# A change to a kernel

A Trainium2 kernel in raw Bass. Each change is traced through the code before it is run; then its result is given, and at the end why.

## The inputs

From the reference program:

~~~python
D_MODEL = 1024
BATCH = 1
SEQ = 256
DEPTH = 2
GRID_W = 64
HEAD_DIM = 128
ATTN_WIDTH = D_MODEL
N_HEADS = ATTN_WIDTH // HEAD_DIM
N_KV_HEADS = 2
GROUP = N_HEADS // N_KV_HEADS
KV_WIDTH = N_KV_HEADS * HEAD_DIM
Q_BLOCK = 128
ROPE_THETA = 10000.0
ROPE_HALF = HEAD_DIM // 2
POOL_WINDOWS = (2, 4, 8, 16)
N_POOL_GROUPS = 4
POOL_WIDTH = D_MODEL // 2
POOL_GROUP_DIM = POOL_WIDTH // N_POOL_GROUPS
IN_COLS = ATTN_WIDTH + 2 * KV_WIDTH + POOL_WIDTH + 2 * D_MODEL
N_PEER_HEADS = 8
PEER_QUERY_DIM = 512
SUBKEY_DIM = PEER_QUERY_DIM // 2
N_KEYS = 128
N_EXPERTS = N_KEYS * N_KEYS
PEER_TOPK = 16
TOKEN_BLOCK = 128
N_ADA = 6
EPS = 1e-6
DEPTH_2 = 4
N_MIXERS = 3
HEAD_DIM_2 = 64
ROT_DIM = HEAD_DIM_2 // 4
ROPE_THETA_2 = 500000.0
NORM_EPS = 1e-6
D_FF = 4 * D_MODEL
DIFF_HEADS = D_MODEL // (2 * HEAD_DIM_2)
DIFF_QK_WIDTH = DIFF_HEADS * 2 * HEAD_DIM_2
DIFF_V_DIM = 2 * HEAD_DIM_2
DIFF_IN = 2 * DIFF_QK_WIDTH + DIFF_HEADS * DIFF_V_DIM
DENSE_Q_BLOCK = 128
MOBA_TOPK = 3
def setup_inputs(seed=0):
    out = dict(first_inputs(seed))
    for name, value in second_inputs(seed + 1).items():
        if name != "x":
            out[name + "_2"] = value
    return out
def setup_inputs(seed=0):
    import zlib
    import numpy as np
    out = dict(_drawn_inputs(seed))
    spreads = {}
    factors = {'q_norm_w': 8.0,
     'k_norm_w': 8.0,
     'pool_scale': 2.972,
     'mlp_norm_g_2': 3.204,
     'diff_lam_q2_2': 4.059,
     'diff_subln_g_2': 3.852,
     'swa_b_in_2': 25.668,
     'swa_sinks_2': 18.377,
     'final_norm_g_2': 7.86}
    for name, (base, spread) in spreads.items():
        noise = np.random.default_rng([zlib.crc32(name.encode()), seed]).standard_normal(out[name].shape)
        drawn = base * np.exp(spread * noise) if base else spread * noise
        out[name] = __import__('jax').numpy.asarray(drawn.astype(out[name].dtype))
    for name, factor in factors.items():
        out[name] = (out[name] * factor).astype(out[name].dtype)
    return out
~~~

## The kernel

This version passes the check below. Parts that the changes do not touch are left out, as marked.

~~~python
from contextlib import ExitStack
import concourse.bass as bass
import numpy as np
from concourse import mybir
F32 = mybir.dt.float32
F32R = mybir.dt.float32r
I32 = mybir.dt.int32
U32 = mybir.dt.uint32
ALU = mybir.AluOpType
ACT = mybir.ActivationFunctionType
AX = mybir.AxisListType.X
P = 128
D = 1024
S = 256
NT = S // P
KC = D // P
UC = 512
RING = 4
RING2 = 2
NPC = 4
DEPTH = 2
EPS = 1e-6
N_ADA = 6
HD1 = 128
NQ1, NKV1 = 8, 2
NPG = 4
PH = 8
NKEY = 128
NEXP = NKEY * NKEY
TOPK = 16
# ... lines 31 to 39 stand in the diff
D_FF = 4096
SWA_IN = 1280
IN_UNITS = [(n * UC, UC) for n in range(6)]
SWA_UNITS = [(D, 256), (0, UC), (UC, 256), (UC + 256, 256)]
POOL_WINDOWS = (2, 4, 8, 16)
CONSTS = [("ident", 128), ("cos", 128), ("sin", 128), ("zero", 512), ("causal", 512),
          ("band", 512), ("pool", 2048), ("inv", 8), ("iota", 16),
          ("m32", 128), ("g16", 16), ("m8", 128)]
COFF = {}
CW = 0
for _n, _w in CONSTS:
    COFF[_n] = (CW, CW + _w)
    CW += _w
CRES = COFF["m8"][0]
def const_table():
    t = np.zeros((P, CW), np.float32)
    def put(name, a):
        lo, hi = COFF[name]
        t[:, lo:hi] = a.reshape(P, hi - lo)
    put("ident", np.eye(P, dtype=np.float32))
    tok = np.arange(S)
    inv1 = (1.0 / (np.float32(10000.0) ** (np.arange(0, 64, 2, dtype=np.float32) / np.float32(64)))).astype(np.float32)
    ang = np.stack([(tok // 64).astype(np.float32)[:, None] * inv1,
# ... lines 63 to 124 left out
        self.pn = 0
        self.slot = [0] * ring
    def next_slot(self):
        s = self.unit % self.ring
        self.unit += 1
        self.slot[s] += 1
        return s, 16 * self.slot[s]
FIRST_UNITS = ([(("ada", 4), 2), (("in", 1), 1), (("ada", 5), 3), (("in", 2), 0), (("ada", 6), 2),
                (("in", 3), 1), (("ada", 7), 3), (("in", 4), 0), (("in", 5), 1), (("ada", 8), 2), (("in", 6), 0),
                (("ada", 9), 3), (("in", 7), 1)])
LATER_UNITS = [(("o", 0), 0), (("o", 1), 1), (("w", 0), 2), (("w", 1), 3)]
NMIX = 4
DENSE_AT = {2: 1, 3: 2, 4: 3}
SOON_AT = {1: 1, 2: 2, 3: 3}
SWA_HIGH_AT = {13: 0, 15: 1, 16: 2, 17: 3}
SPREAD_AT = {3: 1, 6: 2, 9: 3}
O_HIGH_AT = {5: 0, 7: 1, 9: 2, 12: 3}
SUMS = [("ada", n) for n in range(4, 12)]
QUARTERS = 4 * (2 + NMIX)
LATE_BUF = [0, 1, 2, 3, 4, 5, 0, 1, 2, 3, 4, 5, 1, 3, 0, 2, 1, 3, 0, 2, 1, 3, 4, 5]
LATE_BEFORE = [max([i for i in range(j) if LATE_BUF[i] == LATE_BUF[j]], default=None) for j in range(QUARTERS)]
LATE_LANDED = [16 * LATE_BUF[:j + 1].count(LATE_BUF[j]) for j in range(QUARTERS)]
CHUNKS = [(0, 0), (1, 0), (0, 1), (1, 1)] + [(h, t) for h in range(2, PH) for t in range(NT)]
# ... lines 148 to 154 stand in the diff
    for u, slot in FIRST_UNITS + LATER_UNITS:
        n[slot] += 1
        at[u] = (slot, 16 * n[slot])
    return at
UNIT_AT = unit_table()
FIRST_ADA = [("ada", n) for n in range(4, 10)]
INS1 = ["x", "c", "ada_w", "ada_b", "norm_mix_w", "w_in", "q_norm_w", "k_norm_w", "w_attn_o",
        "pool_mix_w", "pool_scale", "w_pool_o", "w_out", "norm_ffn_w", "w_query", "sub_keys",
        "expert_u", "expert_v", "final_norm_w"]
INS2 = ["positions_2", "attn_norm_g_2", "mlp_norm_g_2", "diff_w_in_2", "diff_w_out_2",
        "diff_lam_q1_2", "diff_lam_k1_2", "diff_lam_q2_2", "diff_lam_k2_2", "diff_subln_g_2",
        "moba_w_in_2", "moba_w_out_2", "swa_w_in_2", "swa_b_in_2", "swa_sinks_2", "swa_w_out_2",
        "mlp_w_up_2", "mlp_w_down_2", "final_norm_g_2"]
def program(nc, T, out):
    with ExitStack() as ctx:
        def sb(name, shape, dt=F32):
            return ctx.enter_context(nc.sbuf_tensor(name, shape, dt))
        def sem(name):
            return ctx.enter_context(nc.semaphore(name))
        ctx.enter_context(nc.allow_non_contiguous_dma(reason="small parameter vectors"))
        const = sb("const", [P, CRES])
        def cst(name):
            lo, hi = COFF[name]
# ... lines 178 to 190 left out
        vbuf = sb("vbuf", [P, GB, D])
# ... lines 192 to 209 left out
        vals = sb("vals", [P, 2, TOPK])
        idxu = sb("idxu", [P, 2, TOPK], U32)
        idxf = sb("idxf", [P, 2, TOPK])
        posu = sb("posu", [P, 3, TOPK], U32)
        posfl = sb("posfl", [P, 4, TOPK])
        base_f = sb("base_f", [P, 1])
        tops = sb("tops", [P, 4, TOPK])
        nmx = sb("nmx", [P, 4, 1])
        smax = sb("score_max", [P, 2, NT])
        eidx = sb("eidx", [P, 4, TOPK], U32)
        hdot = sb("hdot", [P, 4, TOPK])
        gel = sb("gel", [P, 4, TOPK])
        eg = sb("eg", [P, 4, TOPK])
        ers = sb("ers", [P, 4, 2])
        actw = sb("actw", [P, 4, TOPK])
        lin = ctx.enter_context(nc.psum_tensor("lin", [P, 4, 512], F32))
        psT = ctx.enter_context(nc.psum_tensor("psT", [P, 2, 512], F32))
        psS = ctx.enter_context(nc.psum_tensor("psS", [P, 2, 512], F32))
        ubuf = proj[:, :, :].rearrange("p t (b d) -> p (t b) d", d=D)
        poolw = vbuf[:, 0:4, :]
        qkT = vbuf[:, 4:8, :].rearrange("p b (h s) -> p (b h) s", s=S)
# ... lines 231 to 235 left out
        x_row = psT[:, :, :].rearrange("p b n -> p (b n)")
# ... lines 237 to 239 left out
        wst = rowb[:, 0, :].rearrange("p (b g c) -> p b g c", b=2, g=TOPK)
        rows2 = wrow[:, 2, :]
        expert_gain = tokb[:, 1, :]
        small = pT[:, 1, :, :].rearrange("p a s -> p (a s)")
        rep_i = small[:, 0:2 * P].rearrange("p (b n) -> p b n", b=2)
        rep_w = small[:, 2 * P:3 * P]
        eidxT = small[:, 3 * P:3 * P + 4 * TOPK].bitcast(U32).rearrange("p (b n) -> p b n", b=4)
        ring3 = ring[:, 3, :, :].rearrange("p k n -> p (k n)")
        ring2 = ring[:, 2, 2:8, :].rearrange("p k n -> p (k n)")
        pr1 = pr[:, :, :, :].rearrange("p a b s -> p (a b s)")
        sm1 = sm[:, 1, :, :].rearrange("p t s -> p (t s)")
        esum = hdot[:, :, :].rearrange("p a (b t) -> p (a b) t", t=NT)
        rsum = gel[:, :, :].rearrange("p a (b t) -> p (a b) t", t=NT)
        esink = actw[:, :, :].rearrange("p a (b t) -> p (a b) t", t=NT)
        nsink = eg[:, 0, :]
        one_col = tops[:, 0, 0:1]
        def pair_exp(i, t):
            if i // 2 % 2 == 0:
                return rope_t[:, 2 * (i % 2) + t, :]
            return proj[:, i % 2, 3072 + t * S:3072 + (t + 1) * S]
        def tr_bank(b):
            return (psT, psS)[b // 4 % 2][:, b // 2 % 2, :]
        def gqa_bank(b):
# ... lines 263 to 276 stand in the diff
        def query_weights(h):
            return ring[:, query_slot(h), :, :] if h else query0
        def idx_at(cb):
            return psS[:, 0, 32 * (cb % 2):32 * (cb % 2) + TOPK]
        def w_at(cb):
            return psS[:, 0, 32 * (cb % 2) + 16:32 * (cb % 2) + 32]
        mixw = sm[:, 0, :, :].rearrange("p t s -> p (t s)").rearrange("p (g n) -> p g n", g=NPG)
        ones = prow[:, :]
        late_at = [proj[:, b % 2, (b // 2) * 2 * UC:(b // 2 + 1) * 2 * UC].rearrange("p (k n) -> p k n", n=UC) for b in range(4)]
        late_at += [cst("pool")[:, b * 2 * UC:(b + 1) * 2 * UC].rearrange("p (k n) -> p k n", n=UC) for b in range(2)]
        mix_sums = modc[:, 0:4 * NMIX]
        mix_acc = [cst("causal"), cst("band"), pr[:, 0, :, :].rearrange("p a b -> p (a b)"), rope_t[:, :, :].rearrange("p a n -> p (a n)")[:, UC:2 * UC]]
        ada_acc = rope_t[:, :, :].rearrange("p (a b) n -> p a (b n)", a=2)
        sc2 = xn[:, :, :].rearrange("p t (b n) -> p (t b) n", n=256)
        bias_row = vbuf[:, 0:2, :].rearrange("p a d -> p (a d)")
        def split_tensor(name, shape, at):
            return nc.alloc_sbuf_tensor_at(name, shape, F32R, offset=at)
        ws = split_tensor("weights_split", [P, NPC, 2, D], ring_at + 2 * 4 * KC * UC)
        xh = split_tensor("xT_high", [P, KC, S], xT_at)
        xl = split_tensor("xT_low", [P, KC, S], vbuf_at + 2 * 4 * D)
        xl1 = split_tensor("first_xT_low", [P, KC, S], tokb_at)
        a_s = split_tensor("act_split", [P, 2, 2, 4 * S], proj_at)
        def raw_unit(slot):
            if slot < 2:
                return ring[:, slot, :, :].rearrange("p k n -> p (k n)")
            return vbuf[:, 4 * slot - 8:4 * slot - 4, :].rearrange("p b d -> p (b d)")
# ... lines 303 to 305 left out
        def square_scrap(i):
            if i < 8:
                return xn[:, 1, i * P:(i + 1) * P]
            return pr1[:, (i - 8) * P:(i - 7) * P] if i < 16 else sm1[:, (i - 16) * P:(i - 15) * P]
# ... lines 310 to 355 left out
        sc_used = sem("scores_copied")
        sm_max = sem("score_max_ready")
        ex_done = sem("exp_done")
        pn_done = sem("probs_ready")
        pt_copied = sem("probs_transposed_copied")
        pt_done = sem("probs_transposed")
        pv_done = sem("heads_done")
        pv_used = sem("heads_copied")
        pl_mm = sem("pool_matmuls")
        pl_cp = sem("pool_copied")
        tok_ready = sem("attention_rows_ready")
        merged_ready = sem("merged_ready")
        x0_ready = sem("first_tile_x_ready")
        rec0_ready = sem("first_tile_reciprocal")
        rstd0_ready = sem("first_tile_rstd")
        ps0_done = sem("first_tile_scores_done")
        ps0_used = sem("first_tile_scores_copied")
        sk_ld = [sem(f"sub_keys_loaded{i}") for i in range(2)]
        sk_done = sem("sub_keys_transposed")
        sk_used = sem("sub_keys_copied")
        q_done = sem("peer_query_done")
        q_used = sem("peer_query_copied")
# ... lines 378 to 385 stand in the diff
        in0_ld = [sem(f"first_unit_quarter_loaded{i}") for i in range(NPC)]
        x_done = sem("x_half_done")
        last_sum = sem("last_expert_sum_done")
        s_rows = sem("last_layers_rows_loaded")
        s_fin = sem("expert_norm_weight_loaded")
        s_late = sem("late_rows_loaded")
        ri_ready = sem("indices_spread")
        it_done = sem("indices_by_pair_done")
        it_used = sem("indices_by_pair_copied")
        rw_ready = sem("weights_spread")
        wt_done = sem("weights_by_pair_done")
        wst_ready = sem("expert_weight_columns_ready")
        xr_ready = sem("token_rows_in_psum")
        h_ready = sem("expert_dots_ready")
        gate_ready = sem("router_exp_ready")
        gelu_ready = sem("gelu_ready")
        rl_done = sem("relu_done")
        a_done = sem("mlp_act_ready")
        hi_ready = sem("piece_high_ready")
        lo_ready = sem("piece_low_ready")
        pc_used = sem("piece_used")
        xh_ready = sem("xT_high_ready")
# ... lines 408 to 425 left out
        cleared = [ld, sk_ld, late_ld, q_ld, [late_read, mix_acc_ready, mix_done, gates_read, q0_ld, s_par, s_wide, s_poolw, x_ready, n_sq, n_rec, n_rstd,
# ... lines 427 to 430 left out
                   idx_ready, u_free, v_free, h_ready, xr_ready, gate_ready, gelu_ready,
# ... lines 432 to 444 left out
        def _(sp):
# ... lines 446 to 481 left out
            for l in range(DEPTH):
# ... lines 483 to 530 left out
                        src = cols_of(T["ada_w"][l], (10 + n) * UC, UC) if n < 2 else cols_of(T["ada_w"][l + 1], (n - 2) * UC, UC)
                        sp.dma_start(late_at[LATE_BUF[j]], src[:, k:k + 2, :]).then_inc(late_ld[LATE_BUF[j]], 16)
                sp.wait_ge(tr_used, 4 + 5)
                late_quarters(0, 1)
                sp.wait_ge(pv_done, GQA.nout)
                late_quarters(2, 3, 4, 5)
                keys_load(0)
                late_quarters(6, 7)
                query_load(0)
                keys_load(1)
                late_quarters(*range(8, 16), 22, 23, 16, 17)
                sp.wait_ge(s_ada, SUM_AT["ada", 11] + 1)
                sp.dma_start(m8[:, :], T["consts"][:, CRES:CW]).then_inc(s_m8, 16)
                late_quarters(18, 19, 20, 21)
                sp.wait_ge(lin_done, 8 + 7)
                query_load(1)
                sp.wait_ge(lin_done, 8 + 10)
                query_load(2)
                sp.wait_ge(lin_done, 8 + 11)
                keys_load(2)
                for h in range(3, PH):
                    sp.wait_ge(q_done, 2 * h - 2)
                    query_load(h)
# ... lines 554 to 560 stand in the diff
                for group in cleared:
                    for s in group:
                        sp.sem_clear(s)
# ... lines 564 to 571 stand in the diff
                        sp.dma_start(cst(name), T["consts"][:, COFF[name][0]:COFF[name][1]]).then_inc(s_masks, 16)
                    sp.dma_start(expert_gain, T["final_norm_w"].rearrange("(a d) -> a d", a=1).to_broadcast([P, D])).then_inc(s_fin, 16)
            C = Counts(RING2)
            C.slot[0] = -1
            for i, m in enumerate(MIXERS2):
                slot = i // 3
                if m is DIFF:
                    if slot:
                        sp.wait_ge(lam_x, 1)
                    for v, name in enumerate(("q1", "k1", "q2", "k2")):
                        sp.dma_start(lamv[:, v, :], T[f"diff_lam_{name}_2"][slot:slot + 1, :].to_broadcast([P, HD2])).then_inc(lam_e, 16)
                w_in, w_o, units = {0: (T["diff_w_in_2"], T["diff_w_out_2"], IN_UNITS),
                                    1: (T["moba_w_in_2"], T["moba_w_out_2"], IN_UNITS),
                                    2: (T["swa_w_in_2"], T["swa_w_out_2"], SWA_UNITS)}[i % 3]
                def unit2(src, kc=KC, cols=UC):
                    slot, _ = C.next_slot()
                    if C.unit > RING2:
                        sp.wait_ge(lo_ready, NPC * (C.unit - RING2))
                    dst = ring[:, slot, :, :].rearrange("p k n -> p (k n)")[:, 0:kc * cols]
                    sp.dma_start(dst.rearrange("p (k n) -> p k n", k=kc), src).then_inc(ld[slot], 16)
                for n, (lo, cols) in enumerate(units):
                    if i == 0 and n == 0:
                        C.next_slot()
# ... lines 595 to 621 left out
        def _(pe):
# ... lines 623 to 677 left out
            def three(out_ap, lhs, rhs, first, last):
                pe.matmul(out_ap, lhs[0], rhs[0], start=first, stop=False, skip_group_check=True)
                pe.matmul(out_ap, lhs[1], rhs[0], start=False, stop=False, skip_group_check=True)
                return pe.matmul(out_ap, lhs[0], rhs[1], start=False, stop=last, skip_group_check=True)
# ... lines 682 to 781 left out
            for l in range(DEPTH):
# ... lines 783 to 910 left out
                            for c in range(2):
                                mm = pe.matmul(psS[:, 1, (2 * t + q) * NKEY:(2 * t + q + 1) * NKEY],
                                               qTx[:, 2 * q + c, t * P:(t + 1) * P], skT[h % 2][:, 2 * q + c, :],
                                               start=(c == 0), stop=(c == 1))
                    mm.then_inc(ps_done, 1)
                def indices_by_pair(c):
                    pe.wait_ge(ri_ready, c + 1)
                    if c == 1:
                        pe.wait_ge(it_used, 1)
                    pe.matmul(idx_at(c), rep_i[:, c % 2, :], cst("g16"), start=True, stop=True,
                              skip_group_check=True).then_inc(it_done, 1)
                def weights_by_pair(c):
                    pe.wait_ge(rw_ready, c + 1)
                    if c + 1 < NCH:
                        pe.wait_ge(it_used, c + 2)
                    pe.matmul(w_at(c), rep_w, cst("g16"), start=True, stop=True, skip_group_check=True).then_inc(wt_done, 1)
                def expert_sum(c):
                    t = CHUNKS[c][1]
                    last = c >= NCH - NT
                    pe.wait_ge(wst_ready, c + 1)
                    if 0 < c < NCH - 2:
                        indices_by_pair(c + 2)
# ... lines 933 to 943 stand in the diff
                        elif s == NSET - 1:
                            mm.then_inc(last_sum, 1)
                        if c in ASKED:
                            if s == (0 if c < 3 else 1):
                                query_keys(ASKED[c])
                                query_rows(ASKED[c], 0)
                                query_rows(ASKED[c], 1)
                            if s == (1 if c < 3 else 2):
                                query_rows(ASKED[c], 2)
                                query_rows(ASKED[c], 3)
                                key_scores(ASKED[c])
                    if c == 0:
                        indices_by_pair(2)
                token_group(0)
                token_group(1)
                pe.wait_ge(pv_used, C.out)
                for u in range(2):
                    slot, landed = UNIT_AT["o", u]
                    pe.wait_ge(ld[slot], landed)
                for k in range(KC):
                    if k % 2 == 0:
                        pe.wait_ge(tr_used, tr0 + k // 2 + 1)
# ... lines 966 to 1014 left out
                        mix_sum(n)
                second_tile_attn(5, KC)
                pe.wait_ge(lin_used, lin0 + 4)
                half_linear(3, 1, mixT, 4, poolw[:, :, 0:UC])
                pe.wait_ge(tr_used, C.tr)
                half_linear(0, 1, mixT, 4, poolw[:, :, UC:2 * UC])
                half_linear(1, 1, xT, KC, ring[:, 1, :, :])
                pe.wait_ge(lin_done, lin0 + 9)
                pe.sem_inc(v_free, 1)
                pe.wait_ge(ps0_used, 1)
                early_keys(1)
                indices_by_pair(0)
                tr2 = C.tr
                pe.wait_ge(lin_used, lin0 + 10)
                for g in range(2):
                    merged_group(1, g, lin[:, g, :])
                pe.wait_ge(q_ld[0], 16)
                pe.wait_ge(sk_used, 2)
                tile_query(1, 0)
                tile_scores(1, 0)
                def merged_copied(k):
                    if k % 4 == 0:
                        pe.wait_ge(tr_used, tr2 + k // 4 + 1)
# ... lines 1038 to 1044 stand in the diff
                pe.wait_ge(ps0_used, 2)
                pe.wait_ge(tr_used, C.tr)
                tile_query(0, 1)
                rows_back(1)
                pe.wait_ge(q_done, 3)
                pe.sem_inc(v_free, 1)
                tile_scores(0, 1)
                if later:
                    pe.wait_ge(it_used, 2)
                    mix_sum(NMIX - 1)
                pe.wait_ge(tr_used, C.tr)
                pe.wait_ge(lin_used, C.lin)
                for b in range(4):
                    mm = pe.matmul(lin[:, b, :], ident, cst("zero"), start=True, stop=False, skip_group_check=True)
                weights_by_pair(0)
                expert_sum(0)
                pe.wait_ge(ps0_used, 3)
                tile_query(1, 1)
                tile_scores(1, 1)
                for c in range(1, NCH):
                    weights_by_pair(c)
                    expert_sum(c)
                pe.wait_ge(go, l + 1)
# ... lines 1068 to 1103 left out
            for i, m in enumerate(MIXERS2):
# ... lines 1105 to 1193 left out
                def down(n, b, q0):
                    wait_loop(pe, a_done, n + (ub + 1))
                    for p in range(NPC):
                        wait_loop(pe, lo_ready, q0 + (p + 1))
                        for t in range(NT):
                            a = [a_s[:, b, q, p * S + t * P:p * S + (t + 1) * P] for q in range(2)]
                            for half in range(2):
                                w = [ws[:, p, q, half * 512:(half + 1) * 512] for q in range(2)]
                                mm = three(lin[:, 2 * half + t, :], a, w, False, False)
                        mm.then_inc(pc_used, 1)
                def last_down(n, b, q0):
                    pe.wait_ge(a_done, n + (ub + 1))
                    for half in range(2):
                        for p in range(NPC):
                            pe.wait_ge(lo_ready, q0 + (p + 1))
                            for t in range(NT):
                                a = [a_s[:, b, q, p * S + t * P:p * S + (t + 1) * P] for q in range(2)]
                                w = [ws[:, p, q, half * 512:(half + 1) * 512] for q in range(2)]
                                mm = three(lin[:, 2 * half + t, :], a, w, False, p == NPC - 1)
                            if half == 1:
# ... lines 1214 to 1216 left out
                        if half == 0:
# ... lines 1218 to 1234 left out
        def _(act):
# ... lines 1236 to 1297 left out
            for l in range(DEPTH):
# ... lines 1299 to 1320 left out
                for n in range(8):
# ... lines 1322 to 1341 left out
                    if n == 4:
                        act.wait_ge(pl_mm, 1)
                        act.activation(mT.rearrange("p a s -> p (a s)"), x_row, ACT.Copy).then_inc(pl_cp, 1)
# ... lines 1345 to 1363 left out
                def query_copies(h):
                    keys_copy(h)
                    for half in range(2):
                        act.wait_ge(q_done, 2 * h + half + 1)
                        lo = 2 - 2 * half
                        act.activation(qTx[:, lo:lo + 2, :].rearrange("p a s -> p (a s)"), psS[:, 1, :], ACT.Copy).then_inc(q_used, 1)
                def token_rows(t):
                    act.activation(x_row, tokb[:, t, :], ACT.Copy).then_inc(xr_ready, 1)
# ... lines 1372 to 1376 left out
                def hidden_gelu(c):
                    cb = c % 4
                    act.wait_ge(h_ready, 16 * c + 16)
# ... lines 1380 to 1396 left out
                for c in range(1, NCH):
                    hidden_gelu(c)
                    if c + 1 < NCH:
# ... lines 1400 to 1553 left out
        def _(dve):
# ... lines 1555 to 1758 left out
            def partial_sums(acc, w, ready, half=None):
                if half != 1:
                    link(dve.tensor_scalar(acc, w[0], cact[:, 0:1], None, ALU.mult))
                for k in {None: range(1, KC), 0: range(1, KC // 2), 1: range(KC // 2, KC)}[half]:
# ... lines 1763 to 1768 left out
            def ada_unit(n, half=None):
# ... lines 1770 to 1772 left out
                if half != 1:
# ... lines 1774 to 1776 left out
                partial_sums(ada_acc[:, q % 2, :], [src[:, k, :] for k in range(KC)], acc_ready, half)
            def late_quarters(lo, hi, last):
                for j in range(lo, min(hi, last)):
# ... lines 1780 to 1805 left out
            def gate_row(a, half, src):
                dve.wait_ge(s_ada, SUM_AT["ada", 6 * a + 4 + half] + 1)
                row = rowb[:, a, half * UC:(half + 1) * UC]
# ... lines 1809 to 1822 left out
            for l in range(DEPTH):
# ... lines 1824 to 1880 left out
                def rotate(t, r):
# ... lines 1882 to 1886 left out
                    tt = [(pr1[:, q * w:(q + 1) * w] if q < 3 else sm1[:, 0:w]).rearrange("p (h f) -> p h f", f=32) for q in range(4)]
# ... lines 1888 to 2000 left out
                dve.sem_inc(u_free, 4)
# ... lines 2002 to 2007 left out
                def topk_part(c, part):
                    h, t = CHUNKS[c]
                    cb = c % 4
                    if part == 0 and c < 4:
                        dve.wait_ge(ps0_done, c + 1)
                        link(dve.tensor_copy(topb[:, 2 * t:2 * t + 2, 0, :], psS[:, 1, 2 * t * NKEY:(2 * t + 2) * NKEY].rearrange("p (a n) -> p a n", n=NKEY)))
                        dve.sem_inc(ps0_used, 1)
                    elif part == 0 and t == 0:
                        dve.wait_ge(ps_done, h - 1)
                        link(dve.tensor_copy(topb[:, :, 0, :], psS[:, 1, :].rearrange("p (a n) -> p a n", n=NKEY)))
                        dve.sem_inc(ps_used, 1)
                    if part < 2:
                        q = part
                        top16(topb[:, 2 * t + q, 0, :], topb[:, 2 * t + q, 1, :], NKEY, vals[:, q, :], idxu[:, q, :])
                        return
                    grid = [P, TOPK, TOPK]
                    def down(a):
                        return a.rearrange("p (a b) -> p a b", b=1).to_broadcast(grid)
                    def along(a):
                        return a.rearrange("p (a b) -> p a b", a=1).to_broadcast(grid)
                    def m(q):
                        return sc2[:, 4 + q, :].rearrange("p (a b) -> p a b", a=TOPK)
                    if part == 2:
# ... lines 2031 to 2037 stand in the diff
                    link(dve.tensor_scalar(posu[:, 1, :], posu[:, 0, :], 4, None, ALU.logical_shift_right))
                    link(dve.tensor_scalar(posu[:, 2, :], posu[:, 0, :], 15, None, ALU.bitwise_and))
                    link(dve.tensor_copy(posfl[:, 0:2, :], posu[:, 1:3, :]))
                    for q in range(2):
                        link(dve.tensor_tensor(m(2 + q), down(posfl[:, q, :]), along(cst("iota")), ALU.is_equal))
                        link(dve.tensor_tensor(m(2 + q), m(2 + q), along(idxf[:, q, :]), ALU.mult))
                        link(dve.tensor_reduce(posfl[:, 2 + q, :], m(2 + q), AX, ALU.add))
                    link(dve.scalar_tensor_tensor(out=posfl[:, 0, :], in0=posfl[:, 2, :], scalar=float(NKEY), in1=posfl[:, 3, :],
                                                  op0=ALU.mult, op1=ALU.add))
                    link(dve.tensor_scalar(posfl[:, 1, :], posfl[:, 0, :], base_f[:, 0:1], None, ALU.add))
                    link(dve.tensor_copy(eidx[:, cb, :], posfl[:, 1, :]))
                    dve.sem_inc(idx_ready, 1)
                    if c >= 2:
                        dve.wait_ge(it_done, c - 1)
                    dve.tensor_tensor(rep_i[:, cb % 2, :].rearrange("p (a k) -> p a k", k=TOPK),
                                      along8(posfl[:, 1, :]), m8[:, :].rearrange("p (a k) -> p a k", k=TOPK),
                                      ALU.mult).then_inc(ri_ready, 1)
                def along8(a):
                    return a.rearrange("p (a k) -> p a k", a=1).to_broadcast([P, 8, TOPK])
                def take_indices(c):
                    dve.wait_ge(it_done, c + 1)
                    dve.tensor_copy(eidxT[:, c % 4, :], idx_at(c)).then_inc(it_used, 1)
                def dots(c, after=None):
                    if after is None:
                        after = {4 * step + 3: [lambda step=step: topk_part(c + 2, step)] for step in range(4)} if c + 2 < NCH else {}
# ... lines 2063 to 2071 stand in the diff
                                do()
                    dve.wait_ge(gate_ready, c + 1)
                    restart_chain()
                    link(dve.reciprocal(ers[:, cb, 1:2], ers[:, cb, 0:1]))
                    dve.wait_ge(gelu_ready, c + 1)
                    link(dve.scalar_tensor_tensor(out=actw[:, cb, :], in0=eg[:, cb, :], scalar=ers[:, cb, 1:2], in1=gel[:, cb, :],
                                                  op0=ALU.mult, op1=ALU.mult))
                    dve.tensor_tensor(rep_w.rearrange("p (a k) -> p a k", k=TOPK), along8(actw[:, cb, :]),
                                      m8[:, :].rearrange("p (a k) -> p a k", k=TOPK), ALU.mult).then_inc(rw_ready, 1)
                    if c + 1 < NCH:
                        take_indices(c + 1)
                    for do in after.get(TOPK - 1, []):
# ... lines 2084 to 2090 stand in the diff
                                      cst("m32").rearrange("p (a s n) -> p a s n", a=1, s=4).to_broadcast(grid),
                                      w_at(c).rearrange("p (b s n) -> p b s n", b=4, s=4).to_broadcast(grid),
                                      ALU.mult).then_inc(wst_ready, 1)
                dve.wait_ge(s_m8, 16)
                for step in range(4):
                    topk_part(0, step)
                late_quarters(20, 22, late)
                gated(1, 0, 2)
                pool_gated(1, 0, 3)
                merged(1, 0)
                pool_gated(1, 1, 0)
                gated(1, 1, 1)
                merged(1, 1)
                dve.wait_ge(merged_ready, 4)
                dve.sem_inc(u_free, 4)
                take_indices(0)
                def norm_second():
                    norm_row(1)
                    C.norm += 1
                    C.xn += 2
                    C.x += 1
                dots(0, {3: [lambda: row_columns(1, 0, lin_bank), lambda: row_columns(1, 1, lin_bank)],
                         7: [lambda: topk_part(1, 0), lambda: topk_part(1, 1)],
# ... lines 2114 to 2123 left out
                dots(2, {4 * i + 3: [lambda i=i, half=half: topk_part(3 + i // 2, 2 * (i % 2) + half) for half in range(2)] for i in range(4)})
                stationaries(2)
                for c in range(3, NCH):
                    dots(c)
                    stationaries(c)
                restart_chain()
                link(dve.tensor_scalar(base_f[:, :], base_f[:, :], float(NEXP), None, ALU.add))
                dve.wait_ge(s_rows, 96)
                link(dve.tensor_copy(posf[:, :], posi[:, :]))
                for t in range(NT):
                    ins = dve.tensor_scalar(ang[:, 0, t, :], cst("inv"), posf[:, t:t + 1], None, ALU.mult)
                link(ins)
                TWO_PI = 2.0 * np.pi
                c1 = 6.28125
                c2 = float(np.array(np.array([TWO_PI - c1], np.float32).view(np.uint32) & np.uint32(0xFFFFF000)).view(np.float32)[0])
                c3 = float(np.float32(TWO_PI - c1 - c2))
                ROUND = 12582912.0
                for q, quarter in ((0, 0.25), (1, 0.0)):
                    a, k, r = ang[:, 0, :, :], ang[:, 1, :, :], ang[:, 4 + q, :, :]
                    link(dve.tensor_scalar(k, a, 1.0 / TWO_PI, quarter, ALU.mult, ALU.add))
                    link(dve.tensor_scalar(k, k, ROUND, None, ALU.add))
                    link(dve.tensor_scalar(k, k, -ROUND, None, ALU.add))
                    link(dve.scalar_tensor_tensor(out=r, in0=k, scalar=-c1, in1=a, op0=ALU.mult, op1=ALU.add))
                    link(dve.scalar_tensor_tensor(out=r, in0=k, scalar=-c2, in1=r, op0=ALU.mult, op1=ALU.add))
                    link(dve.scalar_tensor_tensor(out=r, in0=k, scalar=-c3, in1=r, op0=ALU.mult, op1=ALU.add))
                    if quarter:
                        link(dve.tensor_scalar(r, r, float(np.pi / 2), None, ALU.add))
                    link(dve.tensor_scalar(r, r, 3.1415925, -3.1415925, ALU.min, ALU.max))
# ... lines 2152 to 2158 stand in the diff
                    for n in range(2):
                        tmp = xn[:, t, n * UC:(n + 1) * UC]
                        xs = x[:, t, n * UC:(n + 1) * UC]
                        link(dve.tensor_tensor(tmp, lin[:, 2 * n + t, :], rowb[:, 1, n * UC:(n + 1) * UC], ALU.mult))
                        link(dve.tensor_tensor(xs, xs, tmp, ALU.add))
                    dve.sem_inc(x_done, 1)
                dve.wait_ge(go, l + 1)
                dve.sem_inc(waits_met, 1)
            def rope2(h0, nh, tiles=range(NT)):
                for t in tiles:
                    v = proj[:, t, h0 * HD2:(h0 + nh) * HD2].rearrange("p (h d) -> p h d", d=HD2)
                    x1, x2 = v[:, :, 0:8], v[:, :, 8:16]
                    co = cs2[:, 0, t, :].rearrange("p (a f) -> p a f", a=1).to_broadcast([P, nh, 8])
                    si = cs2[:, 1, t, :].rearrange("p (a f) -> p a f", a=1).to_broadcast([P, nh, 8])
                    tt = [rope_t[:, q, 0:nh * 8].rearrange("p (h f) -> p h f", f=8) for q in range(4)]
                    dve.tensor_tensor(tt[0], x1, co, ALU.mult)
                    dve.tensor_tensor(tt[1], x2, si, ALU.mult)
                    dve.tensor_tensor(tt[2], x2, co, ALU.mult)
                    link(dve.tensor_tensor(tt[3], x1, si, ALU.mult))
                    dve.tensor_tensor(x1, tt[0], tt[1], ALU.subtract)
                    link(dve.tensor_tensor(x2, tt[2], tt[3], ALU.add))
            C = Counts(RING2)
            C.slot[0] = -1
# ... lines 2182 to 2338 left out
                    C.next_slot()
                low(C)
                square(7, 1)
                q0 = NPC * C.unit
                s7, _ = C.next_slot()
                low_at(s7, q0, "flat", D, range(0, 2))
                act_low(7, 1)
                low_at(s7, q0, "flat", D, range(2, NPC))
                residual_half(C, 0, (lin_done, i + 1), st[:, 2:4])
            residual_half(C, 1, (pc_used, NPC * C.unit), st[:, 2:4])
            row_stats(C)
            dve.wait_ge(n_rstd, DEPTH2 + 2)
            for t in range(NT):
                link(dve.scalar_tensor_tensor(out=xn[:, t, :], in0=x[:, t, :], scalar=st[:, 4 + t:5 + t], in1=rowb[:, 1, :],
                                              op0=ALU.mult, op1=ALU.mult))
            dve.sem_inc(xn_ready, 2)
        @block.gpsimd
        def _(pool):
            table = {"u": T["expert_u"].rearrange("l e d -> (l e) d"), "v": T["expert_v"].rearrange("l e d -> (l e) d")}
            for l in range(DEPTH):
                for n in range(8):
                    slot = UNIT_AT["in", n][0] if n else 0
                    pool.wait_ge(hi_ready, NPC * n + NPC)
# ... lines 2362 to 2390 stand in the diff
                        u_rows(c, g)
                        while q < NSET * NCH and q + LAGS[q // NSET] <= 4 * c + g:
                            v_rows(q)
                            q += 1
                for q in range(q, NSET * NCH):
                    v_rows(q)
                layer_end(pool, l)
            C = Counts(RING2)
            C.slot[0] = -1
            for m in MIXERS2:
                for _ in range(4 if m is SWA else 6):
                    C.next_slot()
                q0 = NPC * C.unit
                o_slot, _ = C.next_slot()
                for p in range(NPC):
                    pool.wait_ge(hi_ready, q0 + p + 1)
                    pool.tensor_tensor(part(p, 1, "flat", D), raw_piece(o_slot, p, "flat", D), part(p, 0, "flat", D).bitcast(F32),
                                       ALU.subtract).then_inc(lo_ready, 1)
                for _ in range(17):
                    C.next_slot()
def kernel(**inputs):
    import concourse.bacc as _bacc
# ... lines 2413 to 2425 left out
~~~

## The check

Each version is built for the chip and then run in the instruction-level simulator with its race detector on. The run must end, and the outputs must be finite and agree with the reference within bounds. A version can fail by a data race, a semaphore race, a deadlock, NaN or inf, wrong values, a read of memory that it has not written, or a refusal by the build. The simulator fills memory that was never written with NaN and refuses most reads of bytes that still belong to an earlier tile.

## Change 1, to the kernel above

~~~diff
--- before.py
+++ after.py
@@ -31,9 +31,13 @@
 GB = 8
 NSET = 4
 SETROWS = TOPK // NSET
-VLAG = 2
-LANDED = 16 * PH * NT * TOPK // GB
-VLANDED = 16 * SETROWS * PH * NT
+NVB = 3
+GROUPS = 4 * PH * NT
+UQUAD = [0, 1, 0, 1] + [(2, 0, 1)[i % 3] for i in range(GROUPS - 4)]
+UBEFORE = [max([j for j in range(i) if UQUAD[j] == UQUAD[i]], default=None) for i in range(GROUPS)]
+UTIMES = [UQUAD[:i + 1].count(UQUAD[i]) for i in range(GROUPS)]
+VBUF = [q % NVB for q in range(GROUPS - 1)] + [NVB]
+VTIMES = [VBUF.count(b) for b in range(NVB + 1)]
 DEPTH2 = 4
 HD2 = 64
 ROT = 16
@@ -148,7 +152,7 @@
 NCH = len(CHUNKS)
 ROWS_TAKEN = [1 + sum(CHUNKS[i][1] != CHUNKS[i - 1][1] for i in range(1, c + 1)) for c in range(NCH)]
 ASKED = {1: 2, 2: 3, 3: 4, 5: 5, 7: 6, 9: 7}
-LAGS = [2] * (2 * NT) + [3] * (NCH - 2 * NT - 1) + [2]
+LAGS = [2, 2, 3, 4] + [5] * (NCH - 6) + [4, 3]
 SUM_AT = {u: q for q, u in enumerate(SUMS)}
 def unit_table():
     at, n = {}, [0] * RING
@@ -263,14 +267,18 @@
             return {8: psT[:, 0, :], 0: psT[:, 1, :], 2: psT[:, 0, :], 4: psT[:, 1, :], 6: psS[:, 1, :]}[b]
         def swa_bank(b):
             return {8: psS[:, 1, :], 0: psT[:, 0, :], 2: psT[:, 1, :], 4: lin[:, 2, :], 6: lin[:, 3, :]}[b]
-        def vrow(i):
-            if i < 4:
-                return vbuf[:, i, :]
-            if i < 8:
-                return ring3[:, (i - 4) * D:(i - 3) * D]
-            if i < 12:
-                return ring2[:, (i - 8) * D:(i - 7) * D] if i < 11 else pr1
-            return vbuf[:, i - 8, :]
+        def urow(i, b):
+            if UQUAD[i] == 2:
+                return ring3[:, b * D:(b + 1) * D]
+            return ubuf[:, 4 * UQUAD[i] + b, :]
+        def vrow(q, b):
+            if VBUF[q] == NVB:
+                return urow(GROUPS - 3, b)
+            if VBUF[q] == 0:
+                return vbuf[:, b, :]
+            if VBUF[q] == 1:
+                return ring2[:, b * D:(b + 1) * D] if b < 3 else pr1
+            return vbuf[:, 4 + b, :]
         query0 = vbuf[:, 4:8, :].rearrange("p b (k n) -> p (b k) n", n=UC)
         def query_slot(h):
             return (h - 1) % 2
@@ -378,8 +386,8 @@
         ps_done = sem("peer_scores_done")
         ps_used = sem("peer_scores_copied")
         idx_ready = sem("expert_indices_ready")
-        u_ld = [sem(f"u_rows_landed{i}") for i in range(GB)]
-        v_ld = [sem(f"v_set_landed{i}") for i in range(NSET)]
+        u_ld = [sem(f"u_rows_landed{i}") for i in range(GB + SETROWS)]
+        v_ld = [sem(f"v_set_landed{i}") for i in range(NVB + 1)]
         u_free = sem("u_buffer_free")
         v_free = sem("v_set_free")
         s_m8 = sem("spread_mask_loaded")
@@ -554,7 +562,7 @@
                     if h > 3:
                         sp.wait_ge(sk_done, h - 1)
                     keys_load(h)
-                sp.wait_ge(v_free, NSET * 2 * PH)
+                sp.wait_ge(v_free, NVB + GROUPS - NSET)
                 sp.wait_ge(xr_ready, ROWS_TAKEN[-1])
                 sp.wait_ge(arrive, 4 * l + 4)
                 sp.sem_inc(waits_met, 1)
@@ -564,8 +572,8 @@
                 sp.sem_inc(go, 1)
                 if l + 1 < DEPTH:
                     params(l + 1)
-                for s in range(NSET):
-                    sp.wait_ge(v_ld[s], (l + 1) * VLANDED)
+                for b in range(NVB + 1):
+                    sp.wait_ge(v_ld[b], (l + 1) * 64 * VTIMES[b])
                 first_unit(T["w_in"][l + 1] if l + 1 < DEPTH else T["diff_w_in_2"][0])
                 if l + 1 == DEPTH:
                     for name in ("causal", "band"):
@@ -933,11 +941,12 @@
                     for s in range(NSET):
                         if c == NCH - 1 and s == NSET - 1:
                             pe.sem_inc(arrive, 1)
-                        pe.wait_ge(v_ld[s], l * VLANDED + 64 * (c + 1))
+                        q = NSET * c + s
+                        pe.wait_ge(v_ld[VBUF[q]], 64 * (l * VTIMES[VBUF[q]] + VBUF[:q + 1].count(VBUF[q])))
                         for half in range(2):
                             for b in range(4):
                                 mm = pe.matmul(lin[32 * b:32 * b + 32, 2 * half + t, :], wst[:, c % 2, 4 * b + s, :],
-                                               vrow(SETROWS * s + b)[:, half * 512:(half + 1) * 512], start=False, stop=last and s == NSET - 1,
+                                               vrow(q, b)[:, half * 512:(half + 1) * 512], start=False, stop=last and s == NSET - 1,
                                                skip_group_check=True)
                         if c < NCH - 1:
                             mm.then_inc(v_free, 1)
@@ -1038,7 +1047,8 @@
                 half_linear(2, 1, xT, KC, out_columns(0), merged_copied)
                 half_linear(3, 1, xT, KC, out_columns(1))
                 pe.wait_ge(lin_done, lin0 + 12)
-                pe.sem_inc(v_free, 2)
+                pe.sem_inc(v_free, 1)
+                pe.sem_inc(u_free, 4)
                 normed_rows(1, lambda g: lin[:, g, :])
                 C.norm += 1
                 indices_by_pair(1)
@@ -2031,7 +2041,7 @@
                         link(dve.tensor_copy(idxf[:, :, :], idxu[:, :, :]))
                         link(dve.tensor_tensor(m(0), down(vals[:, 0, :]), along(vals[:, 1, :]), ALU.add))
                         if c >= 4:
-                            dve.wait_ge(v_free, 4 * c - 8)
+                            dve.wait_ge(v_free, NVB + 4 * (c - 3))
                         top16(sc2[:, 4, :], sc2[:, 5, :], 256, tops[:, cb, :], posu[:, 0, :])
                         link(dve.tensor_scalar(nmx[:, cb, :], tops[:, cb, 0:1], -1.0, None, ALU.mult))
                         return
@@ -2063,9 +2073,10 @@
                     cb = c % 4
                     dve.wait_ge(xr_ready, ROWS_TAKEN[c])
                     for k in range(TOPK):
-                        n = 16 * c + k
-                        dve.wait_ge(u_ld[n % GB], l * LANDED + (32 * c + 16 * (k // GB + 1)))
-                        dve.tensor_tensor_reduce(ubuf[:, n % GB, :], ubuf[:, n % GB, :], x_row, 1.0, 0.0,
+                        i, b = 4 * c + k // 4, k % 4
+                        times = l * UQUAD.count(UQUAD[i]) + UTIMES[i]
+                        dve.wait_ge(u_ld[4 * UQUAD[i] + b], 16 * times)
+                        dve.tensor_tensor_reduce(urow(i, b), urow(i, b), x_row, 1.0, 0.0,
                                                  ALU.mult, ALU.add, hdot[:, cb, k:k + 1]).then_inc(h_ready, 1)
                         if k < TOPK - 1:
                             for do in after.get(k, []):
@@ -2084,7 +2095,7 @@
                         do()
                 def stationaries(c):
                     if c >= 2:
-                        dve.wait_ge(v_free, 4 * c)
+                        dve.wait_ge(v_free, NVB + 4 * (c - 1))
                     dve.wait_ge(wt_done, c + 1)
                     grid = [P, 4, 4, 32]
                     dve.tensor_tensor(wst[:, c % 2, :, :].rearrange("p (b s) n -> p b s n", b=4),
@@ -2152,7 +2163,7 @@
                 dve.sem_inc(rope_arg, 1)
                 for t in range(NT):
                     if t == 0:
-                        dve.wait_ge(v_free, NSET * 2 * PH)
+                        dve.wait_ge(v_free, NVB + GROUPS - NSET)
                     else:
                         dve.sem_inc(arrive, 1)
                         wait_loop(dve, last_sum, l + 1)
@@ -2362,29 +2373,32 @@
                     pool.tensor_tensor(part(3, 1, "flat", D), raw_unit(slot)[:, 3 * D:4 * D], part(3, 0, "flat", D).bitcast(F32),
                                        ALU.subtract).then_inc(lo3_ready, 1)
                 def u_rows(c, g):
-                    n = 16 * c + 4 * g
+                    i = 4 * c + g
                     if g == 0:
                         pool.wait_ge(idx_ready, c + 1)
-                    if n >= GB:
-                        pool.wait_ge(h_ready, n - GB + 4)
+                    if UBEFORE[i] is not None:
+                        pool.wait_ge(h_ready, 4 * UBEFORE[i] + 4)
                     else:
-                        pool.wait_ge(u_free, n + 4)
-                    for k in range(4 * g, 4 * g + 4):
+                        pool.wait_ge(u_free, 4 * (UQUAD[i] + 1))
+                    for b in range(4):
                         pool.indirect_dma_start(
-                            out=ubuf[:, (16 * c + k) % GB, :], out_offset=None, in_=table["u"],
-                            in_offset=bass.IndirectOffsetOnAxis(ap=eidx[:, c % 4, k:k + 1], axis=0),
-                        ).then_inc(u_ld[(16 * c + k) % GB], 16)
+                            out=urow(i, b), out_offset=None, in_=table["u"],
+                            in_offset=bass.IndirectOffsetOnAxis(ap=eidx[:, c % 4, 4 * g + b:4 * g + b + 1], axis=0),
+                        ).then_inc(u_ld[4 * UQUAD[i] + b], 16)
                 def v_rows(q):
                     c, s = q // NSET, q % NSET
                     if s == 0:
                         pool.wait_ge(it_used, c + 1)
-                    pool.wait_ge(v_free, q + 1)
+                    if q < GROUPS - 1:
+                        pool.wait_ge(v_free, q + 1)
+                    else:
+                        pool.wait_ge(h_ready, 4 * (GROUPS - 2))
                     for b in range(SETROWS):
                         g = 4 * b + s
                         pool.indirect_dma_start(
-                            out=vrow(SETROWS * s + b), out_offset=None, in_=table["v"],
+                            out=vrow(q, b), out_offset=None, in_=table["v"],
                             in_offset=bass.IndirectOffsetOnAxis(ap=eidxT[:, c % 4, g:g + 1], axis=0),
-                        ).then_inc(v_ld[s], 16)
+                        ).then_inc(v_ld[VBUF[q]], 16)
                 q = 0
                 for c in range(NCH):
                     for g in range(4):
~~~

### Trace

1. Diff in order.
 - Constants: `VLAG`, `LANDED`, `VLANDED` go. `NVB = 3`, `GROUPS = 64` and the tables `UQUAD`, `UBEFORE`, `UTIMES`, `VBUF`, `VTIMES` come.
 - `LAGS` becomes 2, 2, 3, 4, ten fives, 4, 3.
 - `urow` is new and `vrow(q, b)` is remapped; ring3 moves from V to U.
 - `u_ld` has 12 semaphores and `v_ld` has 4, indexed by buffer.
 - SP: the final `v_free` count and `v_ld` totals.
 - PE: the `v_ld` wait and `vrow` operand in `expert_sum`; one `v_free` increment becomes `u_free` by 4.
 - DVE: the `v_free` counts in `topk_part`, `stationaries` and the tail; `urow` and `u_ld` in `dots`.
 - Pool: new waits in `u_rows` and `v_rows`.

2. Tables by hand. UQUAD is 0,1,0,1 and then 2,0,1 repeating from i = 4. `UBEFORE[4]` is None, `UBEFORE[5]` = 2, `UBEFORE[6]` = 3, `UBEFORE[7]` = 4, and later i - 3. Position 61 has (61 - 4) % 3 = 0, so quad 2; 62 is quad 0 and 63 is quad 1. VBUF is q % 3 for q up to 62, giving 21 uses each, and 3 for q = 63. LAGS has 4 + 10 + 2 = 16 entries, which equals NCH.

3. Can a U load overwrite rows still in use? i = 5 waits `h_ready` 12, the end of group 2. i = 63 waits 4*60 + 4 = 244, the end of group 60. `h_ready` rides on the completion of each `tensor_tensor_reduce`, so the reads and the scrap writes are over. Closed by `pool.wait_ge(h_ready, 4 * UBEFORE[i] + 4)`.

4. First use of quad 2: i = 4 waits `u_free` 12. DVE adds 4 twice and PE adds 4 after `pe.wait_ge(lin_done, lin0 + 12)`. That wait covers the readers of `out_columns(1)`, whose unit ("w", 1) sits in slot 3, so ring3 is free. The old code released ring3 to V at this same point.

5. Two engines now increment `u_free`. Could PE's 4 meet the wait for 8 at i = 1 before DVE's second? Before its increment PE runs `half_linear(2, ..., merged_copied)`, which waits `tr_used` above tr2. The tile-1 columns from `lin[:, g, :]` appear to be copied by `row_columns(1, g, lin_bank)` in `dots(0)` after k = 3, behind DVE's second increment on the same queue. The body of `row_columns` is left out; with that reading the increments are ordered 4, 8, 12.

6. V landing counts. Each group adds 4*16 = 64 to one semaphore. q = 3 waits `v_ld[0]` at 128; q = 62 waits 64*21 = 1344 in layer 0. Layer 1 adds l*1344, and buffer 3 adds 64 per layer. The next group in a buffer is issued only after PE has consumed the previous one, so no partial count can satisfy a wait. SP's end wait, (l+1)*64*VTIMES, matches.

7. V reuse. The initial increments are now 1 + 1 + 1 = 3: poolw, ring2 with pr1, and vbuf 4–7. q waits q + 1 = 3 + (q - 3) + 1, the end of set q - 3. For q = 62 that is 63, reached by set 59, the last of chunk 14. Chunk 15 has no `v_free` increments, so 63 is the maximum; q = 63 would ask for 64, and the code uses `h_ready` 4*62 = 248 instead. Group 61, quad 2, is then finished. SP and DVE wait 3 + 64 - 4 = 63, which is reachable.

8. `stationaries(c)` waits 3 + 4(c - 1), all of chunk c - 2, before rewriting `wst[c % 2]`. `topk_part(c, 2)` waits 3 + 4(c - 3), all of chunk c - 4, before slot c % 4 of `eidx` and later `eidxT` is rewritten. The old numbers were the same with 4 in place of 3.

9. Pool order at the start: u0, u1, u2, v0, u3, v1, u4, v2, u5, v3, u6, v4, u7, v5, u8, v6, u9, v7, u10, u11, v8, u12. Does u4 stall something? v1 already waits for PE's same point, so u4 adds nothing. v3 now waits `v_free` 4, set 0 of `expert_sum(0)`. So u6, hence k = 8 of `dots(1)`, needs that set, which needs `wst_ready` 1. Previously only u7 stood behind set 0. The call `stationaries(0)` and the dictionary of `dots(1)` are left out; a PE prerequisite placed at k = 11 would close a cycle, and nothing printed shows one.

10. u10 stands behind v7, which waits `v_free` 8, set 0 of `expert_sum(1)`. That call first runs `indices_by_pair(3)`, needing `ri_ready` 4 from `topk_part(3, 3)`. The dictionary of `dots(2)` runs it after k = 7, and k = 7 needs only u9, issued before v7. The order holds. The PE query work of chunk 1 comes after set 0's increment, so it does not hold v7.

11. A middle trip, c = 8: v27, the last of chunk 6, follows u32. At k = 11 of `dots(8)`, `topk_part(10, 2)` waits 31, the end of chunk 6. u32 needs only `h_ready` 120 and `idx_ready` 9, both earlier. v27 needs set 24, whose `wst` was made after `dots(6)`. No cycle. `take_indices(9)` needs `indices_by_pair(9)` from `expert_sum(7)`, behind chunk 6, which is also supplied.

12. The end: v59 follows u63; v60 follows it, then 61 to 63. PE's set 60 needs `stationaries(15)`, which waits 3 + 56 = 59, the end of chunk 13 (v55, after u60). Good.

13. ring3 underlies pieces 2 and 3 of `ws`, written at the next layer's start by ACT, DVE and Pool. SP waits that q = 63 landed before `first_unit`, but landing is not PE's read. If ACT splits the first unit before anything that follows `last_sum`, this is a race. The Trainium skill's PSUM page warns that a sequencer-only increment does not show completion of earlier matmuls, so `arrive` alone never proved the ring2 reads of set 2 finished in the passing code either. That suggests, without proving, another order through the second `x_done`, which follows `wait_loop(dve, last_sum, l + 1)`. ACT's opening lines of the layer are left out.

14. Operands: the `urow` slices are [P, 1024] FP32 in SBUF, and `ring3` holds 4096 floats, exactly four rows. Reads of x_row in PSUM are unchanged, as one of two inputs. No SBUF is added.

15. Weighing: the counts, reuse and order close on the printed lines. The riskiest new access is the last V group in ring3; its load closes on `pool.wait_ge(h_ready, 4 * (GROUPS - 2))`, while its release to `ws` rests on unseen lines, as does the earlier demand of v3 on `expert_sum(0)`. The forecast is a pass, with a data race at the layer boundary as the main alternative and deadlock next.

Verdict before the run: it passes the check (chance of passing: 69 in 100).

### Result

The version passed the check. It also gave the right result on a Trainium2 chip.

## Why change 1 passed

A near version deadlocked:

~~~text
DeadlockException: Deadlock detected!
simulate(): machine quiescent with 41 timeline(s) still parked — deadlock:
  core 0 I-10566: parked on SemWait { wait: SyncWait { sync_type: semaphore, id: 234, ant_name: Some("layer_go"), wait_mode: sem_ge_imm, wait_value: Some(1), wait_reg: None }, receive_overhead_ns: 4 }
  core 0 I-15063: parked on SemWait { wait: SyncWait { sync_type: semaphore, id: 198, ant_name: Some("last_expert_sum_done"), wait_mode: sem_ge_imm, wait_value: Some(1), wait_reg: None }, receive_overhead_ns: 7 }
[cut]
~~~

From that version to this one (the hunks that bear on the fault; 2 others are left out):

~~~diff
--- before.py
+++ after.py
@@ -37,5 +37,6 @@
 UBEFORE = [max([j for j in range(i) if UQUAD[j] == UQUAD[i]], default=None) for i in range(GROUPS)]
 UTIMES = [UQUAD[:i + 1].count(UQUAD[i]) for i in range(GROUPS)]
-VTIMES = [sum(q % NVB == i for q in range(GROUPS)) for i in range(NVB)]
+VBUF = [q % NVB for q in range(GROUPS - 1)] + [NVB]
+VTIMES = [VBUF.count(b) for b in range(NVB + 1)]
 DEPTH2 = 4
 HD2 = 64
@@ -272,7 +273,9 @@
             return ubuf[:, 4 * UQUAD[i] + b, :]
         def vrow(q, b):
-            if q % NVB == 0:
+            if VBUF[q] == NVB:
+                return urow(GROUPS - 3, b)
+            if VBUF[q] == 0:
                 return vbuf[:, b, :]
-            if q % NVB == 1:
+            if VBUF[q] == 1:
                 return ring2[:, b * D:(b + 1) * D] if b < 3 else pr1
             return vbuf[:, 4 + b, :]
@@ -940,5 +943,5 @@
                             pe.sem_inc(arrive, 1)
                         q = NSET * c + s
-                        pe.wait_ge(v_ld[q % NVB], 64 * (l * VTIMES[q % NVB] + q // NVB + 1))
+                        pe.wait_ge(v_ld[VBUF[q]], 64 * (l * VTIMES[VBUF[q]] + VBUF[:q + 1].count(VBUF[q])))
                         for half in range(2):
                             for b in range(4):
@@ -2387,5 +2390,8 @@
                     if s == 0:
                         pool.wait_ge(it_used, c + 1)
-                    pool.wait_ge(v_free, q + 1)
+                    if q < GROUPS - 1:
+                        pool.wait_ge(v_free, q + 1)
+                    else:
+                        pool.wait_ge(h_ready, 4 * (GROUPS - 2))
                     for b in range(SETROWS):
                         g = 4 * b + s
@@ -2393,5 +2399,5 @@
                             out=vrow(q, b), out_offset=None, in_=table["v"],
                             in_offset=bass.IndirectOffsetOnAxis(ap=eidxT[:, c % 4, g:g + 1], axis=0),
-                        ).then_inc(v_ld[q % NVB], 16)
+                        ).then_inc(v_ld[VBUF[q]], 16)
                 q = 0
                 for c in range(NCH):
~~~

The tightest place is the last V group, q = 63. With `NVB = 3` the printed code adds three initial `v_free` increments, and `if c < NCH - 1:` before `mm.then_inc(v_free, 1)` limits the matmul increments to 15 × 4 = 60, so 63 is the most the semaphore can reach.

The near version ran `pool.wait_ge(v_free, q + 1)` for every q. For q = 63 that asks for 64, so the last V rows were never fetched. PE's last `v_ld` wait could not be met, and `last_sum` was never incremented. The printed part of the message shows the end of this chain, not the Pool wait itself: an instruction parked on `last_expert_sum_done` at 1, likely DVE's `wait_loop(dve, last_sum, l + 1)`. The `layer_go` waiter likely follows from the Pool wait.

This version gives q = 63 a fourth buffer, `urow(GROUPS - 3, b)`, and the wait `pool.wait_ge(h_ready, 4 * (GROUPS - 2))`, which is 248. U group 61 lies in that quad, and its four dots raise the count from 244 to 248, so its reads are over. Groups 62 and 63 use quads 0 and 1, so nothing loads over those rows in the layer. The deciding rule, a wait above the total of its increments, comes from the code.

The trace in hindsight. The forecast was right. Step 7 decided it: it counted 63 as the `v_free` maximum and found the separate wait for q = 63, which is the near version's fault. Steps 5, 9 and 13 rested on left-out lines: the body of `row_columns`, the dictionary of `dots(1)`, and ACT's opening of the next layer. The run shows no semaphore race, no deadlock and no data race there in the order simulated. For step 13 the chip's right result is evidence, but which line orders PE's last read of ring3 before the `ws` writes is not printed.

To carry over. When a buffer ring shrinks and initial grants move to another semaphore, add up every increment the free-count can receive and compare it with the last wait, especially where the final trip skips its increments.
